# A change to a kernel

A Trainium2 kernel in Tile. Each change is traced through the code before it is run; then its result is given, and at the end why.

## The inputs

From the reference program:

~~~python
D_MODEL = 2048
BATCH = 1
SEQ = 512
DEPTH = 2
D_MIX = D_MODEL
CONV_W = D_MIX // 4
CONV_K = 3
SB_HEADS = 8
SB_HD = 128
SB_W = SB_HEADS * SB_HD
SB_BLOCK = 128
GLA_HEADS = 4
GLA_W = D_MIX - CONV_W - SB_W
GLA_DV = GLA_W // GLA_HEADS
GLA_DK = GLA_DV // 2
GLA_LR = 16
GLA_TAU = 16.0
GLA_CHUNK = 64
EPS = 1e-6
IN_SPLITS = (CONV_W,) * 4 + (SB_W,) * 4 + (GLA_HEADS * GLA_DK,) * 2 + (GLA_W,) * 2 + (GLA_LR,)
N_IN = sum(IN_SPLITS)
kernel_name = "hybrid_conv_stickbreak_gla_parallel"
_drawn_inputs = setup_inputs
def setup_inputs(seed: int = 0) -> dict:
    key = jax.random.key(seed)
    ks = jax.random.split(key, 12)
    f32 = jnp.float32
    n = lambda k, shape: jax.random.normal(k, shape, f32)
    x = n(ks[0], (BATCH, SEQ, D_MODEL))
    norm_g = 1.0 + 0.02 * n(ks[1], (DEPTH, D_MODEL))
    w_in = n(ks[2], (DEPTH, D_MODEL, N_IN)) * D_MODEL ** -0.5
    conv_w = n(ks[3], (DEPTH, CONV_K, CONV_W)) * CONV_K ** -0.5
    conv_b = 0.02 * n(ks[4], (DEPTH, CONV_W))
    sb_qn_g = 1.0 + 0.02 * n(ks[5], (DEPTH, SB_HD))
    sb_kn_g = 1.0 + 0.02 * n(ks[6], (DEPTH, SB_HD))
    gla_w_up = n(ks[7], (DEPTH, GLA_LR, GLA_HEADS * GLA_DK)) * GLA_LR ** -0.5
    gla_b_up = 0.02 * n(ks[8], (DEPTH, GLA_HEADS * GLA_DK))
    gla_on_g = 1.0 + 0.02 * n(ks[9], (DEPTH, GLA_DV))
    w_out = n(ks[10], (DEPTH, D_MIX, D_MODEL)) * (D_MIX ** -0.5) * 0.5
    return {"x": x, "norm_g": norm_g, "w_in": w_in, "conv_w": conv_w, "conv_b": conv_b,
            "sb_qn_g": sb_qn_g, "sb_kn_g": sb_kn_g, "gla_w_up": gla_w_up, "gla_b_up": gla_b_up,
            "gla_on_g": gla_on_g, "w_out": w_out}
def setup_inputs(seed=0):
    import zlib
    import numpy as np
    out = dict(_drawn_inputs(seed))
    spreads = {}
    factors = {'norm_g': 4.135,
     'conv_b': 26.472,
     'sb_qn_g': 35.278,
     'sb_kn_g': 35.661,
     'gla_b_up': 63.602,
     'gla_on_g': 64.0}
    for name, (base, spread) in spreads.items():
        noise = np.random.default_rng([zlib.crc32(name.encode()), seed]).standard_normal(out[name].shape)
        drawn = base * np.exp(spread * noise) if base else spread * noise
        out[name] = __import__('jax').numpy.asarray(drawn.astype(out[name].dtype))
    for name, factor in factors.items():
        out[name] = (out[name] * factor).astype(out[name].dtype)
    return out
~~~

## The kernel

This version passes the check below. Parts that the changes do not touch are left out, as marked.

~~~python
import concourse.bass as bass
import concourse.tile as tile
from concourse import bass_isa, mybir
from concourse._compat import with_exitstack
F32 = mybir.dt.float32
F16 = mybir.dt.float16
BF16 = mybir.dt.bfloat16
I32 = mybir.dt.int32
U8 = mybir.dt.uint8
AF = mybir.ActivationFunctionType
ALU = mybir.AluOpType
AX = mybir.AxisListType
LNEXP = "natural_log_exp_and_others"
PSUM = bass.MemoryType.PSUM
DRAM = bass.MemoryType.DRAM
P = 128
EPS = 1e-6
TAU = 16.0
XBITS = 7.0
RED = bass_isa.ReduceOp
CV_H, CV_B, CV_C, CV_G = 0, 512, 1024, 1536
SB_Q, SB_K, SB_V, SB_G = 2048, 3072, 4096, 5120
GL_Q, GL_K, GL_V, GL_G, GL_LR = 6144, 6400, 6656, 7168, 7680
QUICK = ((3, 4, 6), (3, 4, 5, 6))
QUICK_IN = ("conv c 1", "gla gate 1", "conv g 1") + tuple(f"{n} {j}" for n in "gqk" for j in range(4))
AHEAD = (8, 17, 21)
TWICE = ("wm", "wgm", "wq", "ws", "wp", "vu", "bm", "bsmix", "gsmix", "lr", "xr0", "xrm", "xrt", "xtot", "xrstd", "xrs", "qz")
CHUNKS = ((((3, 0), (2, 512)), (3, 2)), (((1, 0), (0, 256)), (1, 0)))
@with_exitstack
def hybrid_trunk(ctx, tc, x, norm_g, w_in, conv_w, conv_b, sb_qn_g, sb_kn_g,
                 gla_w_up, gla_b_up, gla_on_g, w_out, out):
    nc = tc.nc
    V, S, G, T = nc.vector, nc.scalar, nc.gpsimd, nc.tensor
    depth, D = norm_g.shape
    seq = x.shape[1]
    KT = D // P
    NT = seq // P
    HK = KT // 2
    GW = 256
    LR = 16
    GX = GW + LR
    NG = D // GW
    const = ctx.enter_context(tc.tile_pool(name="const", bufs=1))
    stage = ctx.enter_context(tc.tile_pool(name="stage", bufs=2))
    wpool = ctx.enter_context(tc.tile_pool(name="wpool", bufs=3))
    big = ctx.enter_context(tc.tile_pool(name="big", bufs=2))
    work = ctx.enter_context(tc.tile_pool(name="work", bufs=2))
    small = ctx.enter_context(tc.tile_pool(name="small", bufs=2))
    psp = ctx.enter_context(tc.tile_pool(name="psp", bufs=3, space=PSUM))
    psz = ctx.enter_context(tc.tile_pool(name="psz", bufs=2, space=PSUM))
    psm = ctx.enter_context(tc.tile_pool(name="psm", bufs=1, space=PSUM))
    dram = ctx.enter_context(tc.tile_pool(name="dram", bufs=1, space=DRAM))
    uid = [0]
    def nm(s):
        uid[0] += 1
        return f"{s}_{uid[0]}"
    def sm(n, tag, bufs=None):
        return small.tile([P, n], F32, tag=tag, name=nm(tag), bufs=bufs or 1 + (tag in TWICE))
    def wk(shape, tag, bufs=None, dt=F32):
        return work.tile(shape, dt, tag=tag, name=nm(tag), bufs=bufs)
    def newbig(tag, shape, dt, side):
        return big.tile(shape, dt, tag=f"big{side}", name=nm(tag))
    def bank(pool, tag):
        return pool.tile([P, 512], F32, tag=tag, name=nm("ps" + tag))
    def bank2():
        return psz.tile([P, 2, 512], F32, tag="z", name=nm("psz"))
    S.preload_act_table_set(LNEXP)
    xin = x.rearrange("b s d -> (b s) d")
    xs = dram.tile([seq, D], F32, tag="xs", name="xs")
    xt = [newbig("x", [P, 2, D], F32, 1) for _ in range(2)]
    def xload(t):
        nc.sync.dma_start(xt[t // 2][:, t % 2, :], xin[t * P:(t + 1) * P, :])
    grow = wk([4, D // 4], "e")
    nc.sync.dma_start(grow, norm_g[0].rearrange("(r c) -> r c", r=4))
    ngr = const.tile([P, depth, KT], F32, tag="ngr", name="ngr")
# ... lines 76 to 79 left out
    ones = const.tile([P, 1], F32, tag="ones", name="ones")
    V.memset(ones, 1.0)
    epst = const.tile([P, 1], F32, tag="epst", name="epst")
# ... lines 83 to 91 left out
    ident = const.tile([P, P], F32, tag="ident", name="ident")
    V.tensor_scalar(ident, colno, pno, None, ALU.is_equal)
    LEV = [64, 32, 16, 8, 4, 2, 1, 0]
    masks = const.tile([P, len(LEV), P], U8, tag="masks", name="masks")
    def make_masks():
        bits = wk([P, 2, P], "e", dt=I32)
        V.tensor_copy(bits[:, 0, :], colno)
        V.tensor_copy(bits[:, 1, :], pno.to_broadcast([P, P]))
        V.tensor_tensor(bits[:, 0, :], bits[:, 0, :], bits[:, 1, :], ALU.bitwise_xor)
        far = bits[:, 1, :].bitcast(F32)
        V.tensor_copy(far, bits[:, 0, :])
        V.tensor_scalar(bits[:, 1, :], bits[:, 1, :], 0x7F800000, None, ALU.bitwise_and)
        for li, h in enumerate(LEV):
            V.tensor_scalar(masks[:, li, :], far, float(h), None, ALU.is_equal)
    avg = const.tile([P, 1], F32, tag="avg", name="avg")
    G.memset(avg, 1.0 / P)
    HT = P // 2
    def gains(l):
        gb = [wk([P, D // 2], "g") for _ in range(2)]
        for h in range(2):
            S.dma_start(gb[h], norm_g[l, h * (D // 2):(h + 1) * (D // 2)].partition_broadcast(P))
        return gb
    NP = depth * (12 + 4 + 1 + 1 + 2 + 1)
# ... lines 115 to 129 left out
    par = const.tile([P, NP], F32, tag="par", name="par")
    def pcol(k, i):
        return par[:, base[k] + i:base[k] + i + 1]
    def allmax(src, n, tag):
        gm = sm(n, tag + "gm")
        G.partition_all_reduce(gm, src, P, RED.absmax)
        return gm
    def pow2(dst, m, lift, tag):
        c = sm(dst.shape[-1], tag + "pc")
        V.tensor_scalar(c, m, 2.0 ** -90, None, ALU.max)
        V.tensor_scalar(c.bitcast(I32), c.bitcast(I32), 0x7F800000, None, ALU.bitwise_and)
        V.tensor_scalar(dst, c, 2.0 ** lift, None, ALU.mult)
    tables = []
    def order(a, b):
        tc.add_manual_dep(a.ins, b.ins.name, mybir.DependencyInfo(
            mybir.DependencyClass.NoSync, mybir.DependencyReason.DATA), reason="order")
    def rsqrt(dst, src, scale, n, tag):
        r0 = sm(n, tag + "r0")
        ln = S.activation(r0, src, AF.Ln, scale=scale, bias=epst)
        if tables:
            order(ln, tables[-1])
        S.activation(r0, r0, AF.Exp, scale=-0.5)
        m = sm(n, tag + "rm")
        V.tensor_scalar(m, src, scale, EPS, ALU.mult, ALU.add)
        t = sm(n, tag + "rt")
        V.scalar_tensor_tensor(t, r0, -0.5, r0, ALU.mult, ALU.mult)
        V.tensor_tensor(t, t, m, ALU.mult)
        V.scalar_tensor_tensor(dst, t, 1.5, r0, ALU.add, ALU.mult)
    def rsqrt_bits(m, tag):
        n = m.shape[-1]
        r = sm(n, tag + "r0")
        V.tensor_scalar(r.bitcast(I32), m.bitcast(I32), -0.5, float(0x5F375A86), ALU.mult, ALU.add)
        t = sm(n, tag + "rt")
        for i in range(3):
            V.tensor_tensor(t, r, r, ALU.mult)
            V.scalar_tensor_tensor(t, t, -0.5, m, ALU.mult, ALU.mult)
            V.scalar_tensor_tensor(r, t, 1.5, r, ALU.add, ALU.mult)
        return r
    identb = const.tile([P, P], BF16, tag="identb", name="identb")
# ... lines 169 to 171 left out
    def gain_bits(i):
        S.activation(g3[:, i, :], grow, AF.Copy)
        if i < 2:
            V.tensor_tensor(grow, grow, g3[:, i, :], ALU.subtract)
    gps_ = [bank2(), bank2()]
    def spread(h):
        for a in range(2):
            r = 2 * h + a
            for i in range(3):
                T.matmul(gps_[h][:, a, :], identb[:4, r:r + 1].to_broadcast([4, P]), g3[:, i, :], start=i == 0,
                         stop=i == 2)
    def gain_copy(h):
        gb.append(wk([P, D // 2], "g"))
        S.activation(gb[h], gps_[h].rearrange("p a c -> p (a c)"), AF.Copy)
    xun = const.tile([P, depth], F32, tag="xun", name="xun")
    kg = const.tile([P, depth, P], F32, tag="kg", name="kg")
    zun = const.tile([P, depth], F32, tag="zun", name="zun")
    nzun = const.tile([P, depth], F32, tag="nzun", name="nzun")
    nbu = const.tile([P, depth, 2], F32, tag="nbu", name="nbu")
    onmax = const.tile([P, depth], F32, tag="onmax", name="onmax")
    gmx = sm(depth, "gmx")
    gain_bits(0)
    V.tensor_reduce(gmx, ngr, AX.X, ALU.max, apply_absolute_value=True)
# ... lines 195 to 205 left out
    xsc = const.tile([P, depth], F32, tag="xsc", name="xsc")
# ... lines 207 to 209 left out
    for lift in range(2):
        inoff.append(const.tile([P, depth], F32, tag=f"inoff{lift}", name=f"inoff{lift}"))
# ... lines 212 to 214 left out
    cmask = const.tile([P, P], BF16, tag="cmask", name="cmask")
    V.tensor_scalar(cmask, colno, pno, -1e30, ALU.is_ge, ALU.mult)
    heads = const.tile([P, 2], F16, tag="heads", name="heads")
    for h in range(2):
        V.tensor_scalar(heads[:, h:h + 1], pno, 63.5, None, ALU.is_gt if h else ALU.is_lt)
    def layer_consts():
        pps = bank(psm, "m")
        T.transpose(pps[:, :NP], prow, ident[:NP, :NP])
        V.tensor_copy(par, pps[:, :NP])
        for l in range(depth):
            V.tensor_reduce(onmax[:, l:l + 1], pcol("on", l), AX.X, ALU.max, apply_absolute_value=True)
            V.tensor_scalar(onmax[:, l:l + 1], onmax[:, l:l + 1], float(P) ** 0.5, None, ALU.mult)
            gq = sm(2, "kg")
            V.scalar_tensor_tensor(gq[:, 0:1], pcol("qn", l), float(P) ** -0.5, pcol("kn", l), ALU.mult, ALU.mult)
            V.tensor_scalar(gq[:, 1:2], allmax(gq[:, 0:1], 1, "k"), 2.0 ** -20, None, ALU.max)
            pow2(zun[:, l:l + 1], gq[:, 1:2], -20.0, "k")
            V.tensor_scalar(nzun[:, l:l + 1], zun[:, l:l + 1], -1.0, None, ALU.mult)
            V.reciprocal(gq[:, 1:2], zun[:, l:l + 1])
            dg = wk([P, P], "e")
            V.tensor_scalar(gq[:, 0:1], gq[:, 0:1], gq[:, 1:2], 2.0 ** -21, ALU.mult, ALU.mult)
            V.tensor_scalar(dg, ident, gq[:, 0:1], None, ALU.mult)
            T.matmul(pps[:, (l + 1) * P:(l + 2) * P], ones.to_broadcast([P, P]), dg, start=True, stop=True)
            V.tensor_copy(kg[:, l, :], pps[:, (l + 1) * P:(l + 2) * P])
            V.tensor_scalar(nbu[:, l, :], par[:, base["bu"] + 2 * l:base["bu"] + 2 * l + 2], -1.0, None, ALU.mult)
    quick = set()
    specs = []
    def spec(name, l, src, cols):
        if name in (QUICK[l] if src is w_out else QUICK_IN):
            quick.add(len(specs))
        specs.append((l, src, cols))
# ... lines 245 to 249 left out
        def conv(j):
            for n, c0 in (("h", CV_H), ("c", CV_C), ("g", CV_G), ("b", CV_B)):
                spec(f"conv {n} {j}", l, w_in, [(c0 + j * GW, GW)])
# ... lines 253 to 257 left out
        for gi in range(NG):
# ... lines 259 to 263 left out
    def junk(n):
        return wk([P, HK * GX], "junk", 1, dt=U8)[:, :n]
    def fetch(i):
# ... lines 267 to 269 left out
        whole[i] = stage.tile([P, KT, GW], F32, tag="st", name=nm("st"))
# ... lines 271 to 280 left out
    def wmax(i, h):
        if h == 0:
            peak[i] = sm(2 + (i in narrow), "wm")
        sq = S.activation(junk(HK * GW).rearrange("p (k n) -> p k n", k=HK), staged[i][h], AF.Square,
                          accum_out=peak[i][:, h:h + 1])
        if h and i in narrow:
            S.activation(junk(KT * LR).rearrange("p (k n) -> p k n", k=KT), narrow[i], AF.Square,
                         accum_out=peak[i][:, 2:3])
        return sq
# ... lines 290 to 315 left out
    def wpeak0(part):
        if part == 0:
            peak[0] = sm(3, "wm0")
        if part < 2:
            ks = slice(0, HK) if part == 0 else slice(HK // 2, HK)
            n = (ks.stop - ks.start) * GW
            S.activation(junk(n).rearrange("p (k n) -> p k n", n=GW), staged[0][part][:, ks, :GW], AF.Square,
                         accum_out=peak[0][:, part:part + 1])
        else:
            V.tensor_reduce(peak[0][:, 2:3], staged[0][1][:, :HK // 2, :GW], AX.XY, ALU.max,
                            apply_absolute_value=True)
    def whi0(h, q, eng):
        if q == 0:
            wh = wpool.tile([P, HK, GX], F16, tag="wh", name=nm("wh"))
            wl = wpool.tile([P, HK, GX], F16, tag="wl", name=nm("wl"))
            loaded[0][0].append((wh, wl))
        wh = loaded[0][0][h][0]
        ks = slice(q * (HK // 2), (q + 1) * (HK // 2))
        if eng is S:
            S.activation(wh[:, ks, :GW], staged[0][h][:, ks, :GW], AF.Copy, scale=scales[0])
        else:
            V.tensor_scalar(wh[:, ks, :GW], staged[0][h][:, ks, :GW], scales[0], None, ALU.mult)
    hooks, lastmm = [], [None]
    def whi(i, h):
        wh = wpool.tile([P, HK, GX], F16, tag="wh", name=nm("wh"))
        wl = wpool.tile([P, HK, GX], F16, tag="wl", name=nm("wl"))
        hi = S.activation(wh[:, :, :GW], staged[i][h], AF.Copy, scale=scales[i])
        if i in narrow:
            S.activation(wh[:, :, GW:], narrow[i][:, h * HK:(h + 1) * HK, :], AF.Copy, scale=scales[i])
        loaded[i][0].append((wh, wl))
    def wlo(i, h):
        wh, wl = loaded[i][0][h]
        V.scalar_tensor_tensor(wl[:, :, :GW], staged[i][h], scales[i], wh[:, :, :GW], ALU.mult, ALU.subtract)
        if i in narrow:
            V.scalar_tensor_tensor(wl[:, :, GW:], narrow[i][:, h * HK:(h + 1) * HK, :], scales[i], wh[:, :, GW:],
                                   ALU.mult, ALU.subtract)
    def squares(i, mm):
        with tc.high_priority():
            for h in range(2):
                a = wmax(i, h)
                if not h:
                    order(a, mm)
    def parts_of(i, mm):
        with tc.high_priority():
            order(wscale(i), mm)
            if i in quick:
                wsums(i)
                return
            for h in range(2):
                whi(i, h)
                wlo(i, h)
    def hook(mm):
        if hooks:
            hooks.pop(0)(mm)
    def wsums(i):
# ... lines 371 to 373 left out
        for _ in range(3):
            a = [wpool.tile([P, HK, GX], F16, tag=t, name=nm(t)).rearrange("p k c -> p (k c)") for t in ("wh", "wl")]
# ... lines 376 to 379 left out
        def split(b, n):
            h_, l_ = parts[n]
            hi = S.activation(h_, b, AF.Copy, scale=sc)
            V.scalar_tensor_tensor(l_, b, sc, h_, ALU.mult, ALU.subtract)
            return hi
# ... lines 385 to 408 left out
    def weights():
        i = cursor[0]
        cursor[0] += 1
        if i + 2 < len(specs):
            with tc.high_priority():
                fetch(i + 2)
        assert not hooks
        if i and i + 1 < len(specs):
            hooks.extend([lambda mm: squares(i + 1, mm), lambda mm: parts_of(i + 1, mm)])
        return loaded.pop(i)
    fetch(0)
    for t in range(1, NT):
        xload(t)
    fetch(1)
    for dst, ap in rows:
        nc.sync.dma_start(dst, ap)
    ssq = sm(NT * NG, "ssq").rearrange("p (t g) -> p t g", g=NG)
    xscale = {}
    def xnorm(l, t):
        tot = ssq[:, t, 0:1]
        if l:
            tot = sm(1, "xtot")
            V.tensor_tensor(tot, ssq[:, t, 0:1], ssq[:, t, 1:2], ALU.add)
        rstd = sm(1, "xrstd")
        rsqrt(rstd, tot, 1.0 / D, 1, "x")
        rs_ = sm(1, "xrs")
        V.tensor_tensor(rs_, rstd, xsc[:, l:l + 1], ALU.mult)
        xscale[t] = rs_
    def xgain(t, h):
        xv = xt[t // 2][:, t % 2, h * (D // 2):(h + 1) * (D // 2)]
        V.scalar_tensor_tensor(xv, xv, xscale[t], gb[h], ALU.mult, ALU.mult)
    xps = {}
    def xhigh(t, h, dst):
        xv = xt[t // 2][:, t % 2, :]
        xps[t, h] = ps = bank2().rearrange("p a (k c) -> p (a k) c", c=P)
        for i in range(HK):
            k = h * HK + i
            T.matmul(ps[:, i, :], xv[:, k * P:(k + 1) * P], ident, start=i % 4 == 0, stop=True, is_transpose=True,
                     skip_group_check=True)
        S.activation(dst[0][:, t, h * HK:(h + 1) * HK, :], ps, AF.Copy)
    def xlow(t, h, dst, on_pe):
        ps = xps.pop((t, h))
        xh, xl = (a[:, t, h * HK:(h + 1) * HK, :] for a in dst)
        if not on_pe:
            V.tensor_tensor(xl, ps, xh, ALU.subtract)
            return
        for i in range(0, HK, 4):
            T.matmul(ps[:, i:i + 4, :], negi, xh[:, i:i + 4, :], start=False, stop=True, skip_group_check=True)
        S.activation(xl, ps, AF.Copy)
    def xprep(l, t, dst):
        xnorm(l, t)
        for h in range(2):
# ... lines 461 to 466 left out
            parts = wk([P, 2, D // 2], "th", 2, F16)
            S.activation(parts[:, 0], xv, AF.Copy)
            V.tensor_tensor(parts[:, 1], xv, parts[:, 0], ALU.subtract)
            for i in range(2):
                nc.sync.dma_start_transpose(dst[i][:, t, h * HK:(h + 1) * HK, :], parts[:, i])
    def halves(tag, side):
        return [newbig(tag, [P, NT, KT, P], F16, side) for _ in range(2)]
    mix = halves("x", 0)
    mixd = [dram.tile([P, 2 * NT, KT, P], F16, tag=f"mixd{l}", name=f"mixd{l}") for l in range(depth)]
    def xsquare(t):
        S.activation(junk(D), xt[t // 2][:, t % 2, :], AF.Square, accum_out=ssq[:, t, 0:1])
    xsquare(0)
    xnorm(0, 0)
# ... lines 480 to 516 left out
    xlow(2, 0, mix, False)
    xlow(2, 1, mix, False)
    wmax(1, 1)
    wscale(1)
    xhigh(3, 0, mix)
    xhigh(3, 1, mix)
    whi(1, 0)
    xlow(3, 0, mix, False)
    xlow(3, 1, mix, False)
    wlo(1, 0)
    whi(1, 1)
    wlo(1, 1)
    make_masks()
    byhand.__exit__(None, None, None)
    for l in range(depth):
        last = l == depth - 1
        xh, xl = mix
        def project_cols():
            w, u = weights()
            ps = [bank(psp, "p") for _ in range(2)]
            for h in range(2):
                wh, wl = w[h]
                for c, o in enumerate(ps):
                    cs = slice(c * P, (c + 1) * P)
                    for kk in range(HK):
                        k = h * HK + kk
                        st_ = (h == 0 and kk == 0)
                        en = (h == 1 and kk == HK - 1)
                        T.matmul(o, wh[:, kk, cs], xh[:, :, k, :], start=st_, stop=False)
                        T.matmul(o, wh[:, kk, cs], xl[:, :, k, :], start=False, stop=False)
                        mm = T.matmul(o, wl[:, kk, cs], xh[:, :, k, :], start=False, stop=en)
                        if not h and not c and kk in (0, HK - 1):
                            hook(mm)
            lastmm[0] = mm
            return ps, u
        def tok_mm(o, ah, al, w, t, k, n, st_, en):
            wh, wl = w[k // HK]
            kk = k % HK
            T.matmul(o, ah[:, t, k, :], wh[:, kk, :n], start=st_, stop=False, skip_group_check=True)
            T.matmul(o, ah[:, t, k, :], wl[:, kk, :n], start=False, stop=False, skip_group_check=True)
            return T.matmul(o, al[:, t, k, :], wh[:, kk, :n], start=False, stop=en, skip_group_check=True)
        def project_toks(ah, al, late=()):
            w, u = weights()
            ps = [bank(psp, "p") for _ in range(2)]
            rounds = [[k for k in range(h * HK, (h + 1) * HK) if k not in late] for h in range(2)] + [list(late)]
            lastk = [q for q in rounds if q][-1][-1]
            for ks in rounds:
                for t in range(NT):
                    o = ps[t // 2][:, (t % 2) * GW:(t % 2 + 1) * GW]
                    for k in ks:
                        mm = tok_mm(o, ah, al, w, t, k, GW, k == 0 and t % 2 == 0, k == lastk)
                        if not t and k == 0 or t == 1 and k == rounds[0][-1]:
                            hook(mm)
            return ps, u
        def sums_of(src, parts, room):
            def do(f, *a):
                steps.append(f(*a))
            for t in range(2):
                (h11, h12), (h21, h22), (l11, l12), (l21, l22) = (
                    (a[:, q, 0::2, :], a[:, q, 1::2, :]) for a in src for q in (t, t + 2))
                def put(n, a):
                    hi, lo = (p_[:, t] for p_ in parts[n])
                    S.activation(hi, a, AF.Copy)
                    do(V.tensor_tensor, lo, a, hi, ALU.subtract)
                e, g, f = room(t)
# ... lines 582 to 594 left out
        def msums():
            parts = [[wk([P, 2, HK, P], tag, bufs, F16) for _ in range(2)] for tag, bufs in
                     (("zw", None), ("v", None), ("th", 2))]
            parts.append([wk([P, 2, HK, P], tag, 1, F16) for tag in ("raw", "qp")])
            if last:
                free = [a[:, n] for a in [newbig("x", [P, 4, HK, P], F32, 1) for _ in range(2)] for n in range(3)]
                return sums_of(mix, parts, lambda t: free[3 * t:3 * t + 3])
            return sums_of(mix, parts, lambda t: [wk([P, HK, P], tag) for tag in ("g", "g", "kT")])
        def xsums():
            parts = []
            for _ in range(2):
                a = newbig("s", [P, 4, 2, HK, P], F16, 1 - l)
                parts.extend([a[:, 2 * n], a[:, 2 * n + 1]] for n in range(2))
            return sums_of((xh, xl), parts, lambda t: [wk([P, HK, P], tag) for tag in ("zw", "zw", "g")])
# ... lines 609 to 650 left out
        def project(cols, dst):
            if cursor[0] not in quick:
                return project_cols() if cols else project_toks(xh, xl)
            y = dst()
            for _, u in project_quick((xh, xl), insums, y, cols):
                pass
            if cols:
                return [y[:, c, :] for c in range(2)], u
            return [y[:, 2 * b:2 * b + 2, :].rearrange("p a c -> p (a c)") for b in range(2)], u
        def project_by_token(ah, al, n):
            w, u = weights()
            ps = []
            for t in range(NT):
                o = bank(psp, "p")
                for i, (a_, part) in enumerate(((ah, 0), (al, 0), (ah, 1))):
                    for k in range(KT):
                        mm = T.matmul(o[:, :n], a_[:, t, k, :], w[k // HK][part][:, k % HK, :n],
                                      start=i == 0 and k == 0, stop=i == 2 and k == KT - 1)
                        if not t and (not i and not k or i == 2 and k == KT - 1):
                            hook(mm)
                ps.append(o)
                yield t, o, u
        def project_gate(mx=None, logistic=False):
            g = []
            def dst():
                g.append(wk([P, 2, seq], "g"))
                return g[0]
# ... lines 678 to 680 left out
            for c in range(2):
                y = g[:, c, :]
                if logistic:
# ... lines 684 to 688 left out
                    continue
                S.activation(y, ps[c], AF.Copy, scale=u)
                a = wk([P, seq], "ga")
                S.activation(a, y, AF.Abs)
                S.activation(a, a, AF.Exp, scale=-1.0)
                S.activation(a, a, AF.Ln, bias=1.0)
                V.scalar_tensor_tensor(a, y, 0.0, a, ALU.min, ALU.subtract)
                tables.append(S.activation(a, a, AF.Exp))
                V.tensor_tensor(y, y, a, ALU.mult)
            if mx is not None:
                V.tensor_reduce(mx, g, AX.XY, ALU.max, apply_absolute_value=True)
            return g, u
        steps = []
        pmix = sm(8, "pmix")
        split, common = set(), []
        def mixscale(j, m, tag, top=11.0):
            pow2(pmix[:, j:j + 1], m, -top, tag)
            s_ = sm(1, tag + "smix")
            V.reciprocal(s_, pmix[:, j:j + 1])
            return s_
        mix = []
        def mixsplit(k, y, s_, dead):
            y3 = y.rearrange("p (t c) -> p t c", c=P)
            s_ = common[0] if common else s_
            split.add(k)
            if mix:
                hi, lo = (a[:, :, k, :] for a in mix)
            else:
                hl = dead.bitcast(F16).rearrange("p (i t c) -> p i t c", i=2, t=NT)
                hi, lo = hl[:, 0], hl[:, 1]
            S.activation(hi, y3, AF.Copy, scale=s_)
            V.scalar_tensor_tensor(lo, y3, s_, hi, ALU.mult, ALU.subtract)
            if not mix:
                nc.gpsimd.dma_start(mixd[l][:, :, k, :], hl.rearrange("p i t c -> p (i t) c"))
        def mixload():
            mix.extend(halves("m", 1 - l))
            for ks in (slice(0, 2), slice(4, 10), slice(12, KT)):
                assert all(k in split for k in range(ks.start, ks.stop))
                for i in range(2):
                    order(nc.sync.dma_start(mix[i][:, :, ks, :], mixd[l][:, i * NT:(i + 1) * NT, ks, :]), lastmm[0])
        gv = [wk([P, 2, NT, GW], "v", dt=F16) for _ in range(2)]
        gu = sm(2, "gu")
        def split_v(v, t, o):
            S.activation(v[:, 0, t, :], o, AF.Copy, scale=2.0 ** -14)
            V.scalar_tensor_tensor(v[:, 1, t, :], o, 2.0 ** -14, v[:, 0, t, :], ALU.mult, ALU.subtract)
        for t, o, u in project_by_token(xh, xl, GW):
            split_v(gv[0], t, o[:, :GW])
        if l == 0:
            layer_consts()
        V.tensor_scalar(gu[:, 0:1], u, 2.0 ** 35, None, ALU.mult)
        wup = wk([LR, 2 * P], "ga")
        nc.sync.dma_start(wup, gla_w_up[l])
        w3 = wk([LR, 3, 2 * P], "za", dt=BF16)
        wst = wk([P, 2 * P], "kT", dt=BF16)
        for i in range(3):
            S.activation(w3[:, i, :], wup, AF.Copy)
            if i < 2:
                V.tensor_tensor(wup, wup, w3[:, i, :], ALU.subtract)
        for b in range(0, 8, 3):
            for i in range(min(3, 8 - b)):
                nc.sync.dma_start(wst[(b + i) * LR:(b + i + 1) * LR, :], w3[:, i, :])
        tp = bank(psm, "m")
        lr3 = wk([P, NT, 8, LR], "qT", dt=BF16)
        for t, o, u in project_by_token(xh, xl, GX):
            split_v(gv[1], t, o[:, :GW])
            lr = sm(LR, "lr")
            V.tensor_scalar(lr, o[:, GW:GX], u, None, ALU.mult)
            lr_ = lr.rearrange("p (o c) -> p o c", o=1)
            for b, n in ((0, 3), (3, 3), (6, 2)):
                V.tensor_copy(lr3[:, t, b:b + n, :], lr_.to_broadcast([P, n, LR]))
                if b < 6:
                    V.tensor_tensor(lr, lr, lr3[:, t, b, :], ALU.subtract)
            T.matmul(tp[:, t * P:(t + 1) * P], lr3[:, t].rearrange("p b c -> p (b c)"), identb, start=t == 0,
                     stop=t == NT - 1, skip_group_check=True)
        V.tensor_scalar(gu[:, 1:2], u, 2.0 ** 35, None, ALU.mult)
        lrT = wk([P, seq], "e", dt=BF16)
        V.tensor_copy(lrT, tp)
        Pc = wk([P, 2, seq], "raw", 1)
        for p in range(2):
            gp = bank(psm, "m")
            T.matmul(gp, wst[:, p * P:(p + 1) * P], lrT, start=True, stop=True)
            bcol = par[:, base["bu"] + 2 * l + p:base["bu"] + 2 * l + p + 1]
            a = wk([P, seq], "ga")
            S.activation(a, gp, AF.Abs, bias=bcol)
            S.activation(a, a, AF.Exp, scale=-1.0)
            S.activation(a, a, AF.Ln, bias=1.0)
            r_ = wk([P, seq], "za")
            S.activation(r_, gp, AF.Relu, bias=nbu[:, l, p:p + 1], scale=-1.0)
            V.tensor_tensor(a, a, r_, ALU.add)
            for t in range(NT):
                ts_ = slice(t * P, (t + 1) * P)
                V.tensor_tensor_scan(Pc[:, p, ts_], ones.to_broadcast([P, P]), a[:, ts_], 0.0, ALU.mult, ALU.add)
        nT = sm(2 * NT, "nT").rearrange("p (a t) -> p a t", a=2)
        V.tensor_scalar(nT, Pc.rearrange("p a (t c) -> p a t c", c=P)[:, :, :, P - 1], -1.0 / TAU, None, ALU.mult)
        nT01 = sm(2, "nT01")
        V.tensor_tensor(nT01, nT[:, :, 0], nT[:, :, 1], ALU.add)
        scr = [wk([P, 2, 2, seq], *a, F16) for a in (("qp", 1), ("th", 2), ("th", 2))]
        for a in scr:
            G.memset(a, 0.0)
        src16 = [[scr[0][:, b, i, :] for i in range(2)] for b in range(2)]
        tgt16 = [[scr[1][:, b, i, :].rearrange("p (t h c) -> p t h c", t=NT, h=2) for i in range(2)] for b in range(2)]
        att16 = [scr[2][:, i].rearrange("p a c -> p (a c)").rearrange("p (t h c) -> p t h c", t=NT, h=2)
                 for i in range(2)]
        qk = []
        qku = []
        for tag in ("qT", "kT"):
            o = wk([P, 2, seq], tag)
            ps, u = project(True, lambda: o)
            mx = sm(2, tag + "mx")
            for c in range(2):
                V.tensor_reduce(mx[:, c:c + 1], ps[c], AX.X, ALU.max, apply_absolute_value=True)
            gm = allmax(mx, 2, tag)
            m = sm(1, tag + "m")
# ... lines 802 to 806 left out
            for c in range(2):
                S.activation(o[:, c, :], ps[c], AF.Copy, scale=s_)
            qk.append(o)
            un = sm(1, tag + "un")
# ... lines 811 to 815 left out
        V.tensor_scalar(att_u, qku[0], qku[1], 0.125, ALU.mult, ALU.mult)
        V.tensor_scalar(gu, gu, att_u, None, ALU.mult)
        gg, gsc, norms = [], [], []
        for p in range(2):
# ... lines 820 to 824 left out
        def split_src(e, dst, b):
            hi, lo = (dst(a) for a in src16[b])
            S.activation(hi, e, AF.Copy)
            V.tensor_tensor(lo, e, hi, ALU.subtract)
        def split_tgt(e, b):
            for hh in range(2):
                hs = slice(hh * HT, (hh + 1) * HT)
                eh = e[hs].rearrange("p (g c) -> p g c", c=HT)
                hi, lo = (a[hs, :, hh, :] for a in tgt16[b])
                S.activation(hi, eh, AF.Copy)
                V.tensor_tensor(lo, eh, hi, ALU.subtract)
        def mm3(o, sb, ss, tb, g0, g1):
            for i, (a, b) in enumerate(((0, 0), (0, 1), (1, 0))):
                T.matmul(o, src16[sb][a][:, ss], tgt16[tb][b][:, g0:g1].rearrange("p g h c -> p (g h c)"),
                         start=i == 0, stop=i == 2)
        tsl = [slice(t * P, (t + 1) * P) for t in range(NT)]
        for p in range(2):
# ... lines 842 to 847 left out
                def sides(a):
                    a4 = a.rearrange("p (b s j) -> p b s j", s=2, j=h)
                    return a4[:, :, 0, :], a4[:, :, 1, :]
# ... lines 851 to 883 left out
            own = sm(2 * NT, "own")
            S.activation(own, aps, AF.Copy, scale=2.0 ** 14)
            V.copy_predicated(attd.rearrange("p t h c -> p (t h) c"),
                              masks[:, len(LEV) - 1:len(LEV), :].to_broadcast([P, 2 * NT, P]),
                              own.rearrange("p (a o) -> p a o", o=1).to_broadcast([P, 2 * NT, P]))
            for two, bias in ((0, (nT[:, p, 0:1], None, nT[:, p, 2:3], None)),
                              (1, (nT01[:, p:p + 1], nT[:, p, 1:2], None, nT[:, p, 2:3]))):
                e = wk([P, 2, 256], "e")
                n = [0, 0]
                for t in range(NT):
                    tgt = int(t >= 2 if two else t % 2)
                    et = e[:, tgt, n[tgt] * P:(n[tgt] + 1) * P]
                    n[tgt] += 1
                    S.activation(et, Pp[:, tsl[t]], AF.Exp, scale=(-1.0 if tgt else 1.0) / TAU,
                                 bias=bias[t] if bias[t] is not None else 0.0)
                    V.scalar_tensor_tensor(et, et, 1.0, (q_ if tgt else k_)[:, tsl[t]], ALU.min, ALU.mult)
                split_src(e[:, 0, :], lambda a: a[:, :256], two)
                split_tgt(e[:, 1, :], two)
            for i in range(NT):
                S.activation(att16[0][:, i], attd[:, i], AF.Copy, scale=2.0 ** -21)
                V.scalar_tensor_tensor(att16[1][:, i], attd[:, i], 2.0 ** -21, att16[0][:, i], ALU.mult, ALU.subtract)
            ax = [wk([P, 2, 512], tag, dt=F16) for tag in ("za", "za", "e")]
            aps = bank2()
            mm3(aps[:, 0, :256], 0, tsl[0], 0, 0, 2)
# ... lines 908 to 911 left out
            for a, o in zip(ax, (aps[:, 0], aps[:, 1], aps2[:, 0])):
                S.activation(a[:, 0], o, AF.Copy, scale=2.0 ** -21)
                V.scalar_tensor_tensor(a[:, 1], o, 2.0 ** -21, a[:, 0], ALU.mult, ALU.subtract)
            ops2 = bank2()
            for hh in range(2):
                ops_ = ops2[:, hh, :]
                seqmm = [(tsl[t], t, [a[:, t, hh, :] for a in att16]) for t in range(NT)]
                for t, cs, a, g0, g1 in ((0, tsl[1], ax[0], 0, 2), (2, tsl[3], ax[0], 2, 4),
                                         (0, slice(256, 512), ax[1], 0, 4), (1, slice(256, 512), ax[2], 0, 4)):
                    seqmm.append((cs, t, [a[:, i].rearrange("p (g h c) -> p g h c", h=2, c=HT)[:, g0:g1, hh, :]
                                          for i in range(2)]))
                for i, (cs, t, a) in enumerate(seqmm):
                    for n, (vi, ai) in enumerate(((0, 0), (0, 1), (1, 0))):
                        T.matmul(ops_[:, cs], gv[p][:, vi, t, hh * P:(hh + 1) * P], a[ai], start=i == n == 0,
                                 stop=i == len(seqmm) - 1 and n == 2, skip_group_check=True)
            def norm(hh, p=p, ops2=ops2):
                ops_ = ops2[:, hh, :]
                o_ = wk([P, seq], "za")
                V.tensor_scalar(o_, ops_, gu[:, p:p + 1], None, ALU.mult)
                sq = wk([P, seq], "e")
                S.activation(sq, o_, AF.Square)
                ms = bank(psm, "m")
                T.matmul(ms, avg.to_broadcast([P, P]), sq, start=True, stop=True)
                r_ = wk([P, seq], "e")
                S.activation(r_, ms, AF.Ln, bias=epst)
                tables.append(S.activation(r_, r_, AF.Exp, scale=-0.5))
                V.tensor_tensor(sq, r_, r_, ALU.mult)
                V.scalar_tensor_tensor(sq, ms, EPS, sq, ALU.add, ALU.mult)
                V.tensor_scalar(sq, sq, -0.5, 1.5, ALU.mult, ALU.add)
                V.tensor_tensor(r_, r_, sq, ALU.mult)
                V.tensor_tensor(o_, o_, r_, ALU.mult)
                V.scalar_tensor_tensor(o_, o_, pcol("on", l), gg[p][:, hh, :], ALU.mult, ALU.mult)
                mixsplit(12 + 2 * p + hh, o_, gsc[p], gg[p][:, hh, :])
            norms.extend([lambda f=norm: f(0), lambda f=norm: f(1)])
            while not p and norms:
                norms.pop(0)()
        def weight_ratio():
            pmx = allmax(pmix, 8, "r")
            V.tensor_reduce(pmx[:, 0:1], pmx, AX.X, ALU.max)
            mixun[l] = pmx[:, 0:1]
            outoff[l] = [sm(depth, f"outoff{lift}") for lift in range(2)]
            for lift in range(2):
                V.tensor_scalar(outoff[l][lift][:, l:l + 1], pmx[:, 0:1].bitcast(I32), float((50 + lift - 127) << 23),
# ... lines 955 to 959 left out
            for j in [j for j in range(8) if 2 * j in split]:
                ks = slice(2 * j, 2 * j + 1 + (2 * j + 1 in split))
                S.activation(mix[0][:, :, ks, :], mix[0][:, :, ks, :], AF.Copy, scale=rt_[:, j:j + 1])
                V.tensor_scalar(mix[1][:, :, ks, :], mix[1][:, :, ks, :], rt_[:, j:j + 1], None, ALU.mult)
            common.append(rp)
        def conv_in(j, then=lambda: None):
            hb = wk([P, 2, seq], "qT")
            ps, u = project(True, lambda: hb)
            for c in range(2):
                S.activation(hb[:, c, :], ps[c], AF.Copy, scale=u)
            then()
            uc = wk([P, 2, seq], "raw", 1) if j else wk([P, 2, seq], "zw")
            ps, u = project(True, lambda: uc)
            for c in range(2):
                V.scalar_tensor_tensor(uc[:, c, :], ps[c], u, hb[:, c, :], ALU.mult, ALU.mult)
            if j:
                mixload()
            y = wk([P, 2, seq], "kT")
            for c in range(2):
                ch = 2 * j + c
                def w_(i):
                    return pcol("cw", (l * 3 + i) * 4 + ch)
                V.tensor_scalar(y[:, c, :], uc[:, c, :], w_(2), pcol("cb", l * 4 + ch), ALU.mult, ALU.add)
                for d in (1, 2):
                    V.scalar_tensor_tensor(y[:, c, d:], uc[:, c, :seq - d], w_(2 - d), y[:, c, d:], ALU.mult, ALU.add)
            then()
            return y
        def conv_out(j, y, then=lambda: None):
# ... lines 988 to 990 left out
            def limit(m):
                V.tensor_reduce(m, y, AX.XY, ALU.max, apply_absolute_value=True)
                return m
            then()
# ... lines 995 to 1007 left out
        def go():
            if later:
                later.pop(0)()
# ... lines 1011 to 1064 left out
        for j in range(4):
# ... lines 1066 to 1085 left out
            for n in range(2):
                raw = []
                def dst():
                    raw.append(wk([P, NT, GW], *(("kT",) if n else ("raw", 1))))
                    return raw[0]
# ... lines 1091 to 1095 left out
                for b in range(2):
# ... lines 1097 to 1100 left out
                    for i in range(4):
                        cs = slice(i * P, (i + 1) * P)
                        S.activation(e[:, cs], rb.rearrange("p a c -> p (a c)")[:, cs], AF.Square,
                                     accum_out=sq[:, 8 * n + 4 * b + i:8 * n + 4 * b + i + 1])
                u2 = sm(1, "qu2")
                V.tensor_scalar(u2, u, u, 1.0 / P, ALU.mult, ALU.mult)
                V.tensor_scalar(rm[:, 8 * n:8 * n + 8], sq[:, 8 * n:8 * n + 8], u2, EPS, ALU.mult, ALU.add)
                r8 = raw.rearrange("p a (h c) -> p (a h) c", c=P)
                if not n:
                    qu = sm(1, "qu")
                    V.tensor_scalar(qu, u, nzun[:, l:l + 1], 2.0 ** 25, ALU.mult, ALU.mult)
# ... lines 1112 to 1121 left out
                parts = wk([P, 2, NT * GW], "qp", 1, F16)
                S.activation(parts[:, 0], raw.rearrange("p t c -> p (t c)"), AF.Copy, scale=top)
                V.scalar_tensor_tensor(parts[:, 1], raw.rearrange("p t c -> p (t c)"), top, parts[:, 0],
                                       ALU.mult, ALU.subtract)
# ... lines 1126 to 1132 left out
        while later:
            go()
        if not last:
            back = S.preload_act_table_set(LNEXP)
            order(back, tables[-1])
            tables.append(back)
        if not last:
            xt = [newbig("x", [P, 2, D], F32, l) for _ in range(2)]
            ssq = sm(NT * NG, "ssq").rearrange("p (t g) -> p t g", g=NG)
        res_src = xin if l == 0 else xs
        steps, out_ = [], {}
        mh, ml = mix
        def finish(gi, t, n, ps, u, rt, ot):
            cs = slice(gi * GW, (gi + 1) * GW)
            dst = ot[:, t:t + n, :] if last else xt[t // 2][:, t % 2:t % 2 + n, cs]
            out_.setdefault(gi, []).append(
                V.scalar_tensor_tensor(dst, ps.rearrange("p (a c) -> p a c", c=GW)[:, :n, :], u, rt[:, t:t + n, :],
                                       ALU.mult, ALU.add))
            to = out[0] if last else xs
            nc.sync.dma_start(to[t * P:(t + n) * P, cs].rearrange("(t p) c -> p t c", p=P), dst)
            if not last and gi >= NG - 2:
                a = 0 if gi == NG - 2 else gi
                for i in range(t, t + n):
                    S.activation(junk((gi + 1 - a) * GW), xt[i // 2][:, i % 2, a * GW:(gi + 1) * GW], AF.Square,
                                 accum_out=ssq[:, i, gi - NG + 2:gi - NG + 3])
        for gi in range(NG):
            rt = wk([P, NT, GW], "qT")
            S.dma_start(rt, res_src[:, gi * GW:(gi + 1) * GW].rearrange("(t p) c -> p t c", p=P))
            ot = wk([P, NT, GW], "kT") if last else None
            if gi == 1:
                sums = msums()
                for a in steps[AHEAD[0]:]:
                    order(a, out_[0][1])
            if gi == 2:
                for n in range(2):
                    for a in steps[AHEAD[1 + n]:]:
                        order(a, out_[1][n])
            if gi in QUICK[l]:
                y = wk([P, NT, GW], "g")
                for t, u in project_quick(mix, sums, y, False):
                    finish(gi, t, 2, y[:, t:t + 2, :].rearrange("p a c -> p (a c)"), u, rt, ot)
                if gi == max(QUICK[l]) and not last:
                    gb = gains(l + 1)
            elif gi == NG - 1:
                for t, o, u in project_by_token(mh, ml, GW):
                    finish(gi, t, 1, o[:, :GW], u, rt, ot)
                    if not last:
                        with tc.high_priority():
                            xprep(l + 1, t, mix)
            else:
                ps, u = project_toks(mh, ml, (11, 2, 3) if not gi else ())
                for b in range(2):
                    finish(gi, 2 * b, 2, ps[b], u, rt, ot)
_INS = ["x", "norm_g", "w_in", "conv_w", "conv_b", "sb_qn_g", "sb_kn_g",
        "gla_w_up", "gla_b_up", "gla_on_g", "w_out"]
_OUTS = [((1, 512, 2048), "float32")]
def kernel(**inputs):
# ... lines 1190 to 1196 left out
    for name in _INS:
        a = _np.ascontiguousarray(inputs[name])
        arrays[f"in_{name}_dram"] = a
        args.append(nc.dram_tensor(f"in_{name}_dram", a.shape, _mybir.dt.from_np(a.dtype), kind="ExternalInput").ap())
    for i, (shape, dtype) in enumerate(_OUTS):
        dt = _mybir.dt.from_np(_np.dtype(dtype))
        args.append(nc.dram_tensor(f"out_{i}_dram", shape, dt, kind="ExternalOutput").ap())
# ... lines 1204 to 1209 left out
~~~

## The check

Each version is built for the chip and then run in the instruction-level simulator with its race detector on. The run must end, and the outputs must be finite and agree with the reference within bounds. A version can fail by a data race, a semaphore race, a deadlock, NaN or inf, wrong values, a read of memory that it has not written, or a refusal by the build. The simulator fills memory that was never written with NaN and refuses most reads of bytes that still belong to an earlier tile. Tile gives a tile its slot at its first write; tiles of one tag take their slots in the order in which the code first writes them, while other ready work may be reordered; a deadlock over slots is found when the kernel is built.

## Change 1, to the kernel above

~~~diff
--- before.py
+++ after.py
@@ -428,7 +428,7 @@
         tot = ssq[:, t, 0:1]
         if l:
             tot = sm(1, "xtot")
-            V.tensor_tensor(tot, ssq[:, t, 0:1], ssq[:, t, 1:2], ALU.add)
+            V.tensor_reduce(tot, ssq[:, t, :3], AX.X, ALU.add)
         rstd = sm(1, "xrstd")
         rsqrt(rstd, tot, 1.0 / D, 1, "x")
         rs_ = sm(1, "xrs")
@@ -526,7 +526,6 @@
     wlo(1, 0)
     whi(1, 1)
     wlo(1, 1)
-    make_masks()
     byhand.__exit__(None, None, None)
     for l in range(depth):
         last = l == depth - 1
@@ -733,8 +732,6 @@
             V.scalar_tensor_tensor(v[:, 1, t, :], o, 2.0 ** -14, v[:, 0, t, :], ALU.mult, ALU.subtract)
         for t, o, u in project_by_token(xh, xl, GW):
             split_v(gv[0], t, o[:, :GW])
-        if l == 0:
-            layer_consts()
         V.tensor_scalar(gu[:, 0:1], u, 2.0 ** 35, None, ALU.mult)
         wup = wk([LR, 2 * P], "ga")
         nc.sync.dma_start(wup, gla_w_up[l])
@@ -761,6 +758,8 @@
             T.matmul(tp[:, t * P:(t + 1) * P], lr3[:, t].rearrange("p b c -> p (b c)"), identb, start=t == 0,
                      stop=t == NT - 1, skip_group_check=True)
         V.tensor_scalar(gu[:, 1:2], u, 2.0 ** 35, None, ALU.mult)
+        if l == 0:
+            layer_consts()
         lrT = wk([P, seq], "e", dt=BF16)
         V.tensor_copy(lrT, tp)
         Pc = wk([P, 2, seq], "raw", 1)
@@ -782,6 +781,8 @@
         V.tensor_scalar(nT, Pc.rearrange("p a (t c) -> p a t c", c=P)[:, :, :, P - 1], -1.0 / TAU, None, ALU.mult)
         nT01 = sm(2, "nT01")
         V.tensor_tensor(nT01, nT[:, :, 0], nT[:, :, 1], ALU.add)
+        if l == 0:
+            make_masks()
         scr = [wk([P, 2, 2, seq], *a, F16) for a in (("qp", 1), ("th", 2), ("th", 2))]
         for a in scr:
             G.memset(a, 0.0)
@@ -1150,11 +1151,11 @@
                                        ALU.mult, ALU.add))
             to = out[0] if last else xs
             nc.sync.dma_start(to[t * P:(t + n) * P, cs].rearrange("(t p) c -> p t c", p=P), dst)
-            if not last and gi >= NG - 2:
-                a = 0 if gi == NG - 2 else gi
+            if not last and gi >= 5:
+                a = gi if gi > 5 else 0
                 for i in range(t, t + n):
                     S.activation(junk((gi + 1 - a) * GW), xt[i // 2][:, i % 2, a * GW:(gi + 1) * GW], AF.Square,
-                                 accum_out=ssq[:, i, gi - NG + 2:gi - NG + 3])
+                                 accum_out=ssq[:, i, gi - 5:gi - 4])
         for gi in range(NG):
             rt = wk([P, NT, GW], "qT")
             S.dma_start(rt, res_src[:, gi * GW:(gi + 1) * GW].rearrange("(t p) c -> p t c", p=P))
~~~

### Trace

1. Hunks in order.
   - `xnorm`, layer 1: `tot` becomes a `tensor_reduce` over `ssq[:, t, :3]` instead of adding columns 0 and 1.
   - `make_masks()` leaves the prologue; it takes one `"e"` work tile and writes `masks`.
   - `layer_consts()` leaves its place after the first `project_by_token` loop; it takes `bank(psm, "m")`, two `"e"` tiles and small tiles.
   - `layer_consts()` reappears after `gu[:, 1:2]`, ahead of `lrT`.
   - `make_masks()` reappears after `nT01`, for `l == 0`.
   - `finish`: squares begin at `gi >= 5`, with `accum_out` in `ssq` columns `gi - 5`, so 0, 1, 2.

2. Sum of squares: does each column cover its part once? NG = 2048/256 = 8. At gi=5, `a` is 0, so columns 0:1536 go to ssq column 0; gi=6 gives 1536:1792 to column 1; gi=7 gives 1792:2048 to column 2. Together they cover 2048 once. The widest junk is 1536 bytes of HK*GX = 8*272 = 2176. QUICK[0] is (3, 4, 6), so gi=5 goes through `project_toks` and calls `finish(5, 0, 2, ...)` and `finish(5, 2, 2, ...)`, covering tokens 0 to 3.

3. Is column 2 written before the new reduce? For gi=7, `finish(gi, t, 1, ...)` comes before `xprep(l + 1, t, mix)`, which calls `xnorm`, for the same t. The tile is `ssq` from `sm(NT * NG, "ssq")`, with 8 columns per token, so `:3` is in bounds. Operands are fp32 in SBUF, [P,3] to [P,1]. The dependency is tracked by Tile, so this closes.

4. `make_masks` late: who reads `masks` first? Among printed lines, the `copy_predicated` on `attd`, which follows the new call. The left-out scores lines lie between 842 and 883, also after it. Its sources are `colno` and `pno`, whose allocation is left out; nothing is concluded from that. The `"e"` tile has 2*128*4 = 1024 bytes per partition, smaller than the `[P, 2, 256]` fp32 tile of that tag.

5. `layer_consts` late: are its products written before their readers? `par` is read by `bcol` and `nbu` by the Relu bias, both below the new call. `zun`, `nzun`, `kg` and `onmax` have no printed reader earlier in the layer. Data order in the text is fine.

6. Which PSUM slot does the moved block need? `psm` has `bufs=1`, and `bank(psm, "m")` passes no other count. `tp = bank(psm, "m")` is first written by `T.matmul(tp[:, t * P:(t + 1) * P], ...)` at t=0, then at t=1 and t=2, and last at t=3 with stop. Its only read is `V.tensor_copy(lrT, tp)`. After the change, `pps = bank(psm, "m")` is first written by `T.transpose(pps[:, :NP], prow, ...)` before that copy in the text. So `pps` must wait for the release of `tp`, and that release depends on every accessor, the copy included.

7. Can the copy to `lrT` simply run ahead of the transpose? It needs only `tp` as data, and ready work may be reordered. However, its destination `lrT = wk([P, seq], "e", dt=BF16)` is first written by this same copy, and tag `"e"` takes slots in code order. Ahead of it now stand the two `dg = wk([P, P], "e")` tiles, for l=0 and l=1 inside `layer_consts`.

8. What do those two need? `V.tensor_scalar(dg, ident, gq[:, 0:1], ...)` needs `gq`, made from `pcol("qn", l)` and `pcol("kn", l)`, which are slices of `par`. `par` is written by `V.tensor_copy(par, pps[:, :NP])`, after the transpose into `pps`. The cycle is: transpose into `pps` waits for `tp` to be released; `tp` waits for the copy into `lrT`; `lrT` waits for its turn in `"e"` behind both `dg` tiles; `dg` waits for `par`, hence for the transpose.

9. Would spare `"e"` slots break it? The work pool has `bufs=2`, with no override on this tag. Even with a third slot, first writes keep code order, so `lrT` stays behind `dg`. With two, it also needs the first `dg` released, and its reader `T.matmul(pps[:, (l + 1) * P:(l + 2) * P], ..., dg, ...)` writes `pps`. In the old order `layer_consts` ended before `tp` was first written, so no such loop existed.

10. Weighing: the reduce and the square columns close. The relocated `layer_consts` asks for the single `"m"` bank while `tp` still owes its read, and that read's destination queues behind tiles depending on the new bank. The wait is certain at l=0 on any schedule, and is met while slots are assigned in the build. The forecast is a deadlock over slots.

Verdict before the run: it deadlocks (chance of passing: 3 in 100).

### Result

The version deadlocked.

~~~text
DeadlockException: Deadlock detected!
Tile th_134_988 (needed by I-991, InstMemset from kernel.py::788) is waiting for a slot of tag 'th' of pool 'work' (bufs=2); all of that tag's slots are held by th_133_987, th_4_99.
Tile psm_112_898 (needed by I-899, InstMatmult from kernel.py::222) is waiting for a slot of tag 'm' of pool 'psm' (bufs=1); all of that tag's slots are held by psm_90_634.
Tile st_351_2806 (needed by I-2807, InstDMACopy from kernel.py::274) is waiting for a slot of tag 'st' of pool 'stage' (bufs=2); all of that tag's slots are held by st_314_2514, st_333_2664.
Tile zw_313_2513 (needed by I-2637, InstTensorScalarPtr from kernel.py::975) is waiting for a slot of tag 'zw' of pool 'work' (bufs=2); all of that tag's slots are held by zw_234_1717, zw_268_2061.
Tile psp_335_2668 (needed by I-2715, InstMatmult from kernel.py::544) is waiting for a slot of tag 'p' of pool 'psp' (bufs=3); all of that tag's slots are held by psp_315_2517, psp_316_2518, psp_334_2667.
Tile wh_345_2711 (needed by I-2713, InstActivation from kernel.py::342) is waiting for a slot of tag 'wh' of pool 'wpool' (bufs=3); all of that tag's slots are held by wh_324_2557, wh_326_2561, wh_343_2707.
Tile g_347_2787 (needed by I-2788, InstActivation from kernel.py::689) is waiting for a slot of tag 'g' of pool 'work' (bufs=2); all of that tag's slots are held by g_207_1461, g_214_1488.
If the tiles on a line above must be live at the same time, raise bufs= for their tag or give some of them another tag.
  line 1205, in kernel: with _tile.TileContext(nc, schedule_with_timeline_sim=True) as tc:
~~~

## Trying a fix

Steps 6 to 8 found this fault. `psm_112_898`, needed by `InstMatmult` I-899 at line 222, is `pps` at its transpose; its one `"m"` slot is held by `psm_90_634`, which is `tp`. The repair tried here writes `lrT` before `layer_consts()` asks for tiles.

~~~diff
--- before.py
+++ after.py
@@ -759,8 +759,8 @@
                      stop=t == NT - 1, skip_group_check=True)
         V.tensor_scalar(gu[:, 1:2], u, 2.0 ** 35, None, ALU.mult)
+        lrT = wk([P, seq], "e", dt=BF16)
+        V.tensor_copy(lrT, tp)
         if l == 0:
             layer_consts()
-        lrT = wk([P, seq], "e", dt=BF16)
-        V.tensor_copy(lrT, tp)
         Pc = wk([P, 2, seq], "raw", 1)
         for p in range(2):
~~~

The copy now takes its `"e"` slot before both `dg` tiles and frees `tp` for `pps`. `lrT` stays live until the `gp` matmuls, which follow `pps`, so both `dg` tiles must pass through the other slot in turn; slots come from a free pool, which allows that. `th_4_99` is likely a source of `make_masks`, freed once that runs. The left-out home of `prow` is the remaining risk; a pass is likely. Chance of passing: 85 in 100.

The patched version passed the check.

The run confirms the swap; on a chip the patched version was not run. It cures the fault and keeps every hunk of the change, `layer_consts()` staying after the second projection; it gives up nothing shown. No hunk was tested alone. The forecast's reading of `th_4_99`, and its worry over `prow`, were guesses at left-out lines; the pass shows only that neither blocks the build. No other printed place needs mending.

## Why change 1 failed

The deciding rule is the check's: tiles of one tag are first written in code order, so a copy that is ready by its data can still wait for its destination's turn. Before the change `layer_consts()` stood ahead of the first write of `tp`, so the bank and both `dg` tiles came earlier in the code than `tp` and `lrT`.

On a chip. The build stops while the instructions are being ordered, so no program exists and nothing reaches a chip.

The trace in hindsight. The forecast of a deadlock was right. Steps 6 to 8 decided it and hold. The message confirms the wait for the `m` bank; it prints nothing about `"e"`, so that link rests on the code and the ordering rule, and the patched version, which changes only that order, supports it.

Step 4 left the allocation of `colno` and `pno` open; the `th` line hints that a prologue tile was still held, but no printed line shows whose it is. The patched version keeps the late `make_masks()` and the three `ssq` columns and passed, which supports steps 2 to 4.

To carry over. When a block that takes a tile from a one-slot pool moves between the first write and the last read of another tile of that tag, check whether the destination of a read below the block shares a tag with tiles the block writes. If it queues behind tiles that need the block's own bank, the slots form a cycle.
